# A change to a kernel

A Trainium2 kernel in raw Bass. Each change is traced through the code before it is run; then its result is given, and at the end why.

## The inputs

From the reference program:

~~~python
D_MODEL = 2048
BATCH = 1
SEQ = 512
DEPTH = 1
DEC_BATCH = 1
DEC_SEQ = 64
PAST_LEN = 512
CHUNK = 64
HEAD_DIM = 128
D_A = D_MODEL // 2
N_BLOCKS_A = D_A // HEAD_DIM
H_B = D_MODEL // 4 // HEAD_DIM
H_C = D_MODEL // 4 // HEAD_DIM
D_B = H_B * HEAD_DIM
D_C = H_C * HEAD_DIM
D_MIX = D_A + D_B + D_C
CONV_W = 4
LRU_C = 8.0
N_PREV_CHUNKS = 8
BAND = N_PREV_CHUNKS * CHUNK
REL_CLIP = 256
N_REL = 2 * REL_CLIP + 1
D_FF = 4 * D_MODEL
D_IN = 2 * D_A + 3 * D_B + 3 * D_C + H_C
SPLITS = (D_A, 2 * D_A, 2 * D_A + D_B, 2 * D_A + 2 * D_B, 2 * D_A + 3 * D_B,
          2 * D_A + 3 * D_B + D_C, 2 * D_A + 3 * D_B + 2 * D_C, 2 * D_A + 3 * D_B + 3 * D_C)
ALPHA = (2 * DEPTH) ** 0.25
BETA = (8 * DEPTH) ** -0.25
Q_BLOCK = 128
SCALE = HEAD_DIM ** -0.5
LN_EPS = 1e-5
NEG = -1e30
kernel_name = "hybrid_streaming_encoder_step"
~~~

The reference program's inputs, by name, type and shape:

~~~text
x_prompt: float32 [1, 512, 2048]
x_sample: float32 [1, 64, 2048]
state_conv: float32 [1, 1, 3, 1024]
state_lru: float32 [1, 1, 1024]
cache_band_k: float32 [1, 1, 512, 4, 128]
cache_band_v: float32 [1, 1, 512, 4, 128]
cache_fox_k: float32 [1, 1, 512, 4, 128]
cache_fox_v: float32 [1, 1, 512, 4, 128]
cache_fox_logf: float32 [1, 1, 512, 4]
w_in: float32 [1, 2048, 5124]
w_conv: float32 [1, 4, 1024]
b_conv: float32 [1, 1024]
w_rg_a: float32 [1, 8, 128, 128]
b_rg_a: float32 [1, 1024]
w_rg_x: float32 [1, 8, 128, 128]
b_rg_x: float32 [1, 1024]
lru_lambda: float32 [1, 1024]
rel_bias: float32 [1, 4, 513]
b_forget: float32 [1, 4]
g_mix: float32 [1, 2048]
w_out: float32 [1, 2048, 2048]
ln1_g: float32 [1, 2048]
ln1_b: float32 [1, 2048]
w_up: float32 [1, 2048, 8192]
w_down: float32 [1, 8192, 2048]
ln2_g: float32 [1, 2048]
ln2_b: float32 [1, 2048]
~~~

## The kernel

This version passes the check below. Parts that the changes do not touch are left out, as marked.

~~~python
import concourse.bass as bass
from concourse import mybir
from contextlib import ExitStack
F32, F32R = mybir.dt.float32, mybir.dt.float32r
ALU, ACT, AX = mybir.AluOpType, mybir.ActivationFunctionType, mybir.AxisListType
D, SEQ, DEC, PAST, HD, DA, DFF = 2048, 512, 64, 512, 128, 1024, 8192
TOK, HALF = SEQ + DEC, (SEQ + DEC) // 2
KT = D // 128
NA = DA // 128
NH = 4
CONV = 4
NREL, CLIP = 513, 256
# ... lines 13 to 18 left out
UK, UC = 8, 256
# ... lines 20 to 55 left out
def encoder_step(nc, x_prompt, x_sample, state_conv, state_lru, band_k, band_v, fox_k, fox_v, fox_logf,
# ... lines 57 to 61 left out
    with ctx:
# ... lines 63 to 105 left out
        VV = [r.sb(f"v_tile{q}", [128, 2, HALF]) for q in range(2)]
# ... lines 107 to 123 left out
        R = sb("resid", [128, KT, TOK])
# ... lines 125 to 134 left out
        F6, F5 = ([r.sb(f"x1_{n}_{p}", [128, UK, HALF], F32R) for p in ("hi", "lo")] for n in ("e6", "e1"))
# ... lines 136 to 138 left out
        HE6, HB01, HE1 = (r.sb(f"h_{n}", [128, UK, HALF]) for n in ("e6", "b01", "e1"))
# ... lines 140 to 152 left out
        S = r.sb("scores", [128, S_ALL])
# ... lines 154 to 184 left out
        F7, F3 = ([r.sb(f"x1_{n}_{p}", [128, UK, HALF], F32R) for p in ("hi", "lo")] for n in ("e7", "b11"))
# ... lines 186 to 188 left out
        HE7 = r.sb("h_e7", [128, UK, HALF])
# ... lines 190 to 239 left out
        PS = ctx.enter_context(nc.psum_tensor("psum", [128, 8, 512], F32))
# ... lines 241 to 244 left out
        HE4, HB10_E = R[:, UK:KT, 0:HALF], R[:, UK:KT, HALF:TOK]
        X1 = dict(b00=R[:, 0:UK, 0:HALF], b01=R[:, 0:UK, HALF:TOK], b10=R[:, UK:KT, 0:HALF], b11=R[:, UK:KT, HALF:TOK])
# ... lines 247 to 293 left out
        xs_out, combo = sem("x1_out"), sem("x1_combination")
        f_hi, f_lo = sem("x1_hi"), sem("x1_lo")
# ... lines 296 to 299 left out
        sig, post = sem("sigma"), sem("combined")
# ... lines 301 to 304 left out
        part_in = [sem(f"part_in{p}") for p in range(4)]
# ... lines 306 to 348 left out
        w_view = {n: w.rearrange("(k p) c -> p k c", p=128)
                  for n, w in (("in", w_in), ("out", w_out), ("up", w_up), ("down", w_down))}
# ... lines 351 to 362 left out
        def lo(dve, G, s):
            dve.wait_ge(hi_done, G * 2 + (s + 2))
            dve.tensor_tensor(WL[s][:, :, :], RAW[s][:, :, :], WH[s][:, :, :].bitcast(F32),
                              ALU.subtract).then_inc(lo_done, 1)
# ... lines 367 to 390 left out
        def up_unit(i, j, g):
            return w_view["up"][:, UK * j:UK * j + UK, bass.ds(g * (2 * UC) + UC * i, UC)]
# ... lines 393 to 418 left out
        def tile_a(su, a, n):
            t, out, first = ((VV[0], vd_out[0], 5 * su), (CQ[0], cd_out[0], 7 * su),
                             (VV[1], vd_out[1], 5 * su), (CQ[1], cd_out[1], 7 * su))[a % 4]
# ... lines 422 to 428 left out
        def _(sp):
# ... lines 430 to 469 left out
            for a in range(2 * N_SB):
                if a == 2 * N_SB - 2:
                    sp.wait_ge(combo, 4)
                    sp.wait_ge(f_lo, 6)
# ... lines 474 to 487 left out
            sp.dma_start(VV[0][:, :, :], v_rows(0)).then_inc(v_in[0], 16)
            def load_1b(it, q):
# ... lines 490 to 497 left out
                sp.dma_start(VV[1 - q][:, :, :], v_rows(g + 1)).then_inc(v_in[1 - q], 16)
# ... lines 499 to 503 left out
            def load_h_next(su):
                sp.wait_ge(unit_done, phase_a(su - 1) + 7 + 3 if su else N_1B)
                sp.dma_start(HB10[:, :, :], h_factor(1, 0, su)).then_inc(part_in[3], 16)
            def load_a(su, g, n):
# ... lines 508 to 515 left out
                sp.dma_start(HE1[:, :, :], h_factor(0, 0, su)).then_inc(part_in[0], 16)
                sp.wait_ge(unit_done, n + 2 + 3)
                sp.dma_start(HE7[:, :, :], h_factor(1, 1, su)).then_inc(part_in[2], 16)
# ... lines 519 to 521 left out
                sp.dma_start(HB01[:, :, :], h_factor(0, 1, su)).then_inc(part_in[1], 16)
# ... lines 523 to 526 left out
                sp.dma_start(HB10_E, h_factor(1, 0, su)).then_inc(part_in[3], 16)
# ... lines 528 to 541 left out
            def load_v(su, b):
# ... lines 543 to 546 left out
                sp.dma_start(VV[b % 2][:, :, :], v_rows(g)).then_inc(v_in[b % 2], 16)
# ... lines 548 to 588 left out
            for p in range(4):
                sp.dma_start(ACC[:, 4 * p:4 * p + 4, :], XS[4 * p:4 * p + 4, :, :].rearrange("k p c -> p k c")).then_inc(part_in[p], 16)
# ... lines 591 to 593 left out
            for b in range(N_BLOCK):
# ... lines 595 to 597 left out
                sp.dma_start(R[:, 4 * b:4 * b + 4, :], YD[4 * b:4 * b + 4, :, :].rearrange("k p c -> p k c")).then_inc(part_in[b], 16)
# ... lines 599 to 613 left out
        def _(act):
# ... lines 615 to 812 left out
            def hi_1a(a):
                buf, landed, count = raw_1a(a)
                act.wait_ge(landed, count)
# ... lines 816 to 848 left out
            def snapshot(it, q):
# ... lines 850 to 854 left out
                act.activation(VV[q][:, 0, :], PS[:, 0, 0:HALF], ACT.Copy).then_inc(snap, 1)
                act.wait_ge(unit_done, g * 2 + (N_1A + 3))
                act.activation(VV[q][:, 1, :], PS[:, 1, 0:HALF], ACT.Copy).then_inc(snap, 1)
                act.wait_ge(snap, g * 2 + 2)
                act.dma_start(v_rows(g), VV[q][:, :, :]).then_inc(va_out[q], 16)
            for g in range(N_SB):
# ... lines 861 to 867 left out
                elif g == 9:
                    act.wait_ge(combo, 1)
# ... lines 870 to 872 left out
                elif g == 13:
                    act.wait_ge(combo, 4)
                    act.wait_ge(f_lo, 5)
# ... lines 876 to 887 left out
                elif g == 9:
                    act.wait_ge(combo, 2)
                    factor_hi(F7, X1["b01"])
                elif g == 11:
                    act.wait_ge(combo, 3)
# ... lines 893 to 905 left out
            def hi_a(su, a):
                buf, landed, count = raw_a(su, a)
                act.wait_ge(landed, count)
                act.wait_ge(unit_done, phase_a(su) + a + 1)
                act.activation(WH[a % 2][:, :, :], buf[:, :, :], ACT.Copy).then_inc(hi_done, 1)
            def f2_hi(su):
                act.wait_ge(part_in[3], 16 * (2 * su + 1))
                factor_hi(F2, HB10[:, :, :])
            def superblock(g, n, q, up=True, f2=None, then=None):
# ... lines 915 to 917 left out
                if isinstance(then, int):
                    act.wait_ge(lo_done, n + 3 + 3)
                    act.wait_ge(part_in[0], 16 * (then + 1))
                    factor_hi(F1, HE1[:, :, :])
                if up:
                    act.wait_ge(post, g * 6 + 9)
# ... lines 924 to 929 left out
                else:
                    hi_a(then, 0)
                    act.wait_ge(part_in[2], 16 * (then + 1))
                    act.wait_ge(unit_done, n + 3 + 3)
                    factor_hi(F3, HE7[:, :, :])
                if f2 is not None:
                    f2_hi(f2)
                if up:
                    act.wait_ge(post, g * 6 + 11)
# ... lines 939 to 949 left out
                if up:
                    act.wait_ge(post, g * 6 + 12)
                    squared(VV[q], -1.0)
                    act.dma_start(h_rows(1, g)[:, :, 0:HALF], VV[q][:, :, :]).then_inc(v_out[q], 16)
# ... lines 954 to 964 left out
            def first_products(su):
                A = phase_a(su)
                g, _ = sb_down(su, 0)
                for a in range(8):
# ... lines 969 to 978 left out
                    if a == 1:
                        act.wait_ge(combo, 4 * su + 5)
                        factor_hi(F7, HE7[:, :, :])
                    elif a == 2:
                        act.wait_ge(combo, 4 * su + 6)
                        factor_hi(F6, HE6[:, :, :])
                    elif a == 3:
                        act.wait_ge(combo, 4 * su + 7)
                        factor_hi(F5, HE1[:, :, :])
                    elif a == 4:
                        act.wait_ge(combo, 4 * su + 8)
                        factor_hi(F4, HE4)
# ... lines 991 to 994 left out
            for su in range(N_SUPER):
                first_products(su)
                for b in range(N_BLOCK):
                    g, n = sb_down(su, b)
                    then = None if b < N_BLOCK - 1 else su + 1 if su + 1 < N_SUPER else "plain"
                    superblock(g, n, b % 2, up=False, f2=su + 1 if b == 2 and su + 1 < N_SUPER else None, then=then)
# ... lines 1001 to 1030 left out
        def _(dve):
            chain = Chain(dve, dve_c)
            for s, n in ((lo_done, 2), (hi_done, 1), (unit_done, 2), (ev[0], 1), (ev[1], 1), (stg_out[0], 16), (stg_out[1], 16), (kv_out[0], 64),
                         (kv_out[1], 64), (pv_done, 2), (yv, 1), (tp, 4), (bf_done, 1),
                         (va_out[0], 16), (va_out[1], 16), (ca_out[0], 16), (ca_out[1], 16), (c_out[0], 16), (c_out[1], 16),
                         (v_out[1], 16), (post, 6), (d_ev[0], 1), (d_ev[1], 1)):
                dve.sem_inc(s, n)
            chain(dve.memset(eps[:, :], EPS))
            def x_lo(k):
                dve.wait_ge(xh_done, k + 1)
                at = 1024 * (2 + k % 2)
                dve.tensor_tensor(XL[:, k, 0:TOK], PSF[:, at:at + TOK], XH[:, k, :].bitcast(F32),
                                  ALU.subtract).then_inc(xl_done, 1)
# ... lines 1044 to 1057 left out
            dve.tensor_tensor(WF8[:, :, NH:2 * NH], FRAW[:, :, :], WF8[:, :, 0:NH].bitcast(F32), ALU.subtract).then_inc(wf_lo, 1)
            lo(dve, 1, 0)
            dve.wait_ge(vec_done, 2)
            chain(dve.tensor_scalar(half_b[:, 0, :], VT1[:, 88:96], 0.5, None, ALU.mult))
            chain(dve.tensor_scalar(half_b[:, 1, :], VT2[:, 0:8], 0.5, None, ALU.mult))
# ... lines 1063 to 1071 left out
            for z, e, u, ln, out in cases:
                chain(dve.tensor_scalar(u, u, 1.0, None, ALU.subtract))
# ... lines 1074 to 1076 left out
                chain(dve.tensor_tensor(u, u, e, ALU.mult))
                chain(dve.tensor_tensor(ln, ln, u, ALU.mult))
                chain(dve.scalar_tensor_tensor(out, z, 0.0, ln, ALU.min, ALU.subtract))
            chain(dve.tensor_scalar(c_sp[:, 0, :], LZ[:, 3, :], 4.0, None, ALU.mult))
            chain(dve.tensor_scalar(c_sp[:, 1, :], LZ[:, 3, :], -4.0, None, ALU.mult))
            dve.wait_ge(vec_done, 3)
            chain(dve.memset(ZB[:, :], 1.0))
            chain(dve.tensor_tensor_scan(FP[:, 0:SEQ], ZB[:, 0:SEQ], ZT[:, 0:SEQ], 0.0, ALU.mult, ALU.add))
            chain(dve.tensor_tensor_scan(FS[:, 0:PAST], ZB[:, 0:PAST], CL[:, :], 0.0, ALU.mult, ALU.add))
            dve.tensor_tensor_scan(FS[:, PAST:], ZB[:, 0:DEC], ZT[:, SEQ:], FS[:, PAST - 1:PAST], ALU.mult, ALU.add)\
# ... lines 1087 to 1094 left out
            with dve.Fori(0, NA) as i:
# ... lines 1096 to 1099 left out
                chain(dve.tensor_scalar(XC[:, :], xa[:, 0:CW], tap(0), BC[:, bass.ds(i, 1)], ALU.mult, ALU.add))
                for j in range(1, CONV - 1):
                    chain(dve.scalar_tensor_tensor(XC[:, :], xa[:, j:j + CW], tap(j), XC[:, :], ALU.mult, ALU.add))
                j = CONV - 1
                dve.scalar_tensor_tensor(XC[:, :], xa[:, j:j + CW], tap(j), XC[:, :], ALU.mult, ALU.add).then_inc(conv_done, 1)
                lo(dve, i + (G_B + 1), 0)
                dve.wait_ge(ti_done, i + 1)
                chain(dve.scalar_tensor_tensor(UX[:, :], TI[:, :], 1.0, XC[:, :], ALU.add, ALU.mult))
                dve.wait_ge(a2_done, i + 1)
                dve.scalar_tensor_tensor(T1[:, :], HS[:, :], 1.0, T1[:, :], ALU.add, ALU.mult).then_inc(m2_done, 1)
                dve.wait_ge(th_done, i + 1)
                dve.scalar_tensor_tensor(GG[:, :], TH[:, :], 1.0, g, ALU.add, ALU.mult)
                dve.wait_ge(sq_fix, i + 1)
                chain(dve.tensor_tensor(UX[:, :], UX[:, :], T1[:, :], ALU.mult))
                dve.tensor_tensor_scan(HS[:, 0:SEQ], AA[:, 0:SEQ], UX[:, 0:SEQ], 0.0, ALU.mult, ALU.add)
                chain(dve.tensor_tensor_scan(HS[:, SEQ:TOK], AA[:, S_AT:S_AT + DEC], UX[:, S_AT:S_AT + DEC],
                                             H0[:, bass.ds(i, 1)], ALU.mult, ALU.add))
                dve.scalar_tensor_tensor(g, HS[:, 0:TOK], 0.5, GG[:, :], ALU.mult, ALU.mult).then_inc(y_done, 1)
# ... lines 1118 to 1124 left out
            for k in range(NA):
                dve.scalar_tensor_tensor(YF[:, k, :], YF[:, k, :], GM[:, k:k + 1], SSA[:, :], ALU.mult, ALU.mult).then_inc(ya_done, 1)
# ... lines 1127 to 1129 left out
            for k in range(KT):
                dve.wait_ge(r_alpha, k + 1)
                dve.scalar_tensor_tensor(R[:, k, 0:TOK], XH[:, k, :].bitcast(F32), ALPHA, R[:, k, 0:TOK], ALU.mult, ALU.add).then_inc(r_init, 1)
                if 0 <= k - 2 < NA:
                    dve.wait_ge(yh_done, k - 1)
                    dve.tensor_tensor(YL[:, k - 2, :], YF[:, k - 2, :], YH[:, k - 2, :].bitcast(F32), ALU.subtract).then_inc(y_ready, 1)
            dve.wait_ge(r_init, KT)
            dve.wait_ge(m_done, 1)
            def head(q, it, par):
# ... lines 1139 to 1141 left out
                def score(i):
# ... lines 1143 to 1151 left out
                    chain(dve.scalar_tensor_tensor(tile_s(i, n), src, SCALE, bias, ALU.mult, ALU.add))
                    dve.tensor_reduce(small[0:n, i, 0:1], tile_s(i, n), AX.X, ALU.max, negate=True).then_inc(mx, 1)
                def normalise(i):
# ... lines 1155 to 1157 left out
                    dve.tensor_scalar(tile_s(i, n), tile_s(i, n), small[0:n, i, 2:3], None, ALU.mult).then_inc(pn, 1)
# ... lines 1159 to 1187 left out
            def y_lo(k):
                dve.wait_ge(yh_done, k + 1)
                dve.tensor_tensor(YL[:, k, :], YF[:, k, :], YH[:, k, :].bitcast(F32), ALU.subtract).then_inc(y_ready, 1)
            for k in range(NA, KT):
# ... lines 1192 to 1195 left out
                dve.scalar_tensor_tensor(YF[:, k, :], YF[:, k, :], GM[:, k:k + 1], n[:, :], ALU.mult, ALU.mult).then_inc(y_g, 1)
# ... lines 1197 to 1208 left out
            def centre(p, h):
                dve.wait_ge(ln_mean, h + 1)
                t = quarter(p, h)
                dve.scalar_tensor_tensor(t, wide(PS[:, 4, 0:HALF]), -1.0 / D, t, ALU.mult, ALU.add).then_inc(ln_xc, 1)
# ... lines 1213 to 1226 left out
            def scaled(p, h):
                t = quarter(p, h)
                dve.tensor_tensor(t, t, wide(RS[:, :]), ALU.mult).then_inc(ln_scaled, 1)
            def factor_lo(F, src, n):
                dve.wait_ge(f_hi, n)
                dve.tensor_tensor(F[1][:, :, :], src, F[0][:, :, :].bitcast(F32), ALU.subtract).then_inc(f_lo, 1)
# ... lines 1233 to 1247 left out
            def lo_1b(n, par, src):
                dve.wait_ge(hi_done, n + 2)
                dve.tensor_tensor(WL[par][:, :, :], src[:, :, :], WH[par][:, :, :].bitcast(F32), ALU.subtract).then_inc(lo_done, 1)
            def lo_1a(a):
                buf, _, _ = raw_1a(a)
                dve.wait_ge(hi_done, N_1A + a + 2)
                dve.tensor_tensor(WL[a % 2][:, :, :], buf[:, :, :], WH[a % 2][:, :, :].bitcast(F32), ALU.subtract).then_inc(lo_done, 1)
# ... lines 1255 to 1285 left out
                elif v == 12:
                    scaled(2, 0)
                elif v == 13:
                    factor_lo(F1, X1["b00"], 1)
                elif v == 14:
                    factor_lo(F2, X1["b10"], 2)
            for a in range(2 * N_SB):
                g = a // 2
                if a == 2 * N_SB - 1:
                    dve.wait_ge(unit_done, N_1B + 1)
                    sigma1(0, 0)
                    sigma2(0, 0)
                if a % 2:
                    dve.wait_ge(unit_done, N_1A + a + 3)
                    dve.wait_ge(snap, a + 1)
                    dve.wait_ge(ca_out[g % 2], g // 2 * 16 + 16)
                    dve.tensor_tensor(CQ[g % 2][:, :, :], PS[:, 2:4, 0:HALF], VV[g % 2][:, :, :], ALU.add).then_inc(c00_add, 1)
                if a < 2 * N_SB - 2:
                    lo_1a(a + 2)
                if a == 0:
                    for m in range(2):
                        dve.wait_ge(o_ev[m], 16)
                    dve.tensor_tensor(SQ[0][:, :, :], R[:, 0:UK, HALF:TOK], R[:, UK:KT, HALF:TOK], ALU.add).then_inc(ln_sum, 1)
                elif a == 1:
                    dve.wait_ge(ln_sum, KT + 1)
                    t = SQ[0][:, 0:4, :]
                    dve.tensor_tensor(t, t, SQ[0][:, 4:8, :], ALU.add).then_inc(ln_sum, 1)
                elif a in (3, 4):
                    for p in (2 * (a - 3), 2 * (a - 3) + 1):
                        centre(p, 1)
                elif a == 6:
                    fold(SQ[0], 4, 0, 1)
                elif a == 7:
                    fold(SQ[1], 4, 1, 1)
                    join(1)
                elif a == 10:
                    rstd(1)
                    scaled(0, 1)
                elif a == 11:
                    scaled(1, 1)
                    scaled(2, 1)
                elif a == 12:
                    scaled(3, 1)
                elif a == 17:
                    dve.wait_ge(x1_done, 2 * KT)
                    dve.wait_ge(xs_out, 32)
                    dve.tensor_tensor(X1["b00"], X1["b00"], X1["b01"], ALU.subtract).then_inc(combo, 1)
                    dve.wait_ge(combo, 1)
                elif a == 18:
                    dve.tensor_tensor(X1["b01"], X1["b11"], X1["b01"], ALU.subtract).then_inc(combo, 1)
                    dve.wait_ge(combo, 2)
                elif a == 19:
                    factor_lo(F5, X1["b00"], 3)
                elif a == 20:
                    factor_lo(F7, X1["b01"], 4)
                elif a == 21:
                    factor_lo(F3, X1["b11"], 5)
                elif a == 22:
                    dve.wait_ge(f_lo, 3)
                    dve.scalar_tensor_tensor(X1["b00"], X1["b00"], -1.0, X1["b11"], ALU.mult, ALU.subtract).then_inc(combo, 1)
                    dve.wait_ge(combo, 3)
                elif a == 24:
                    factor_lo(F6, X1["b00"], 6)
                elif a == 25:
                    dve.scalar_tensor_tensor(X1["b10"], X1["b00"], -1.0, X1["b10"], ALU.mult, ALU.subtract).then_inc(combo, 1)
                    dve.wait_ge(combo, 4)
                elif a == 27:
                    factor_lo(F4, X1["b10"], 7)
            def h_remainder(c, par, p):
                dve.wait_ge(h_hi, c * 4 + (p + 1))
                t = slice(2 * p, 2 * p + 2)
                dve.tensor_tensor(HB[par][1][:, t, :], HR[par][:, t, :], HB[par][0][:, t, :].bitcast(F32),
                                  ALU.subtract).then_inc(h_ready, 1)
            def lo_a(su, a):
                buf, _, _ = raw_a(su, a)
                dve.wait_ge(hi_done, phase_a(su) + a + 2)
                dve.tensor_tensor(WL[a % 2][:, :, :], buf[:, :, :], WH[a % 2][:, :, :].bitcast(F32), ALU.subtract).then_inc(lo_done, 1)
            def factor_rest(F, raw, n):
                dve.wait_ge(f_hi, n)
                dve.tensor_tensor(F[1][:, :, :], raw[:, :, :], F[0][:, :, :].bitcast(F32), ALU.subtract).then_inc(f_lo, 1)
# ... lines 1366 to 1372 stand in the diff
                dve.wait_ge(unit_done, n + 1 + 3)
                dve.wait_ge(post, g * 6 + 7)
                dve.wait_ge(*c_wait[0])
                dve.tensor_tensor(CQ[0][:, :, :], PS[:, 2:4, 0:HALF], VV[q][:, :, :], ALU.add).then_inc(post, 1)
                dve.wait_ge(sig, g * 4 + 4)
                lo_1b(n + 3, 1 - q, SIG2)
                if then is None:
                    dve.wait_ge(lo_done, n + 2 + 3)
                    sigma1(g + 1, 1 - q)
                dve.wait_ge(unit_done, n + 2 + 3)
                dve.wait_ge(post, g * 6 + 8)
                dve.wait_ge(*c_wait[1])
                if up:
                    dve.tensor_tensor(CQ[1][:, :, :], PS[:, 4:6, 0:HALF], CQ[0][:, :, :], ALU.add).then_inc(post, 1)
                else:
                    dve.scalar_tensor_tensor(CQ[1][:, :, :], PS[:, 4:6, 0:HALF], -1.0, CQ[0][:, :, :], ALU.mult, ALU.subtract).then_inc(post, 1)
                dve.tensor_tensor(VV[q][:, :, :], PS[:, 4:6, 0:HALF], VV[q][:, :, :], ALU.add).then_inc(post, 1)
                if then is None:
                    dve.wait_ge(lo_done, n + 3 + 3)
                    sigma2(g + 1, 1 - q)
                lo_1b(n + 4, q, S11[q])
                dve.wait_ge(unit_done, n + 3 + 3)
                dve.wait_ge(post, g * 6 + 9)
                dve.tensor_tensor(CQ[0][:, :, :], PS[:, 6:8, 0:HALF], CQ[0][:, :, :], ALU.add).then_inc(post, 1)
                if then is None:
                    dve.wait_ge(sig, g * 4 + 6)
                    lo_1b(n + 5, 1 - q, SIG2)
                elif then == "plain":
                    lo(dve, G_D, 0)
                    for p in range(4):
                        h_remainder(0, 0, p)
                else:
                    lo_a(then, 0)
                    factor_rest(F1, HE1, 7 * then + 9)
                if f2 is not None:
                    factor_rest(F2, HB10, 7 * f2 + 8)
                dve.wait_ge(unit_done, n + 4 + 3)
                dve.wait_ge(post, g * 6 + 10)
                if up:
                    dve.tensor_tensor(VV[q][:, :, :], PS[:, 2:4, 0:HALF], VV[q][:, :, :], ALU.add).then_inc(post, 1)
                else:
                    dve.scalar_tensor_tensor(VV[q][:, :, :], PS[:, 2:4, 0:HALF], -1.0, VV[q][:, :, :], ALU.mult, ALU.subtract).then_inc(post, 1)
                if then is None:
                    sigma3(g + 1, 1 - q)
                    lo_1b(n + 6, q, S10[q])
                elif then == "plain":
                    lo(dve, G_D, 1)
                else:
                    lo_a(then, 1)
                    factor_rest(F3, HE7, 7 * then + 10)
            dve.wait_ge(sig, 2)
            lo_1b(N_1B, 0, SIG2)
            sigma3(0, 0)
            lo_1b(N_1B + 1, 1, S10[1])
            for q in range(2):
                dve.wait_ge(ca_out[q], 16 * (N_SB // 2 + 1))
            def superblock_up(it, q, **kw):
                g = it * 2 + q
                superblock(g, unit_1b(g, 0), q, it * 16 + 16, [(c, g * 16 + 16) for c in c_out], **kw)
            with dve.Fori(0, N_SB // 2 - 1) as it:
                for q in range(2):
# ... lines 1434 to 1465 stand in the diff
                        dve.wait_ge(unit_done, A + 4 + 3)
                        sigma1(g, 0)
                        sigma2(g, 0)
                    elif a == 6:
# ... lines 1470 to 1478 stand in the diff
                for b in range(N_BLOCK):
                    g, n = sb_down(su, b)
                    then = None if b < N_BLOCK - 1 else su + 1 if su + 1 < N_SUPER else "plain"
                    superblock(g, n, b % 2, 16 * (g // 2 + 1), [c_free(i, su, b) for i in range(2)], up=False,
                               f2=su + 1 if b == 2 and su + 1 < N_SUPER else None, then=then)
            for u in range(8):
                for m in range(2):
                    t = ACC[:, 2 * u + m, :]
                    dve.wait_ge(part_in[u // 2], 16 * ((N_SUPER if u < 6 else 2 * N_SUPER) + 2))
                    chain(dve.scalar_tensor_tensor(t, t, ALPHA, R[:, 2 * u + m, :], ALU.mult, ALU.add))
                    dve.wait_ge(*((unit_done, N_D + u + 3) if m else (d_m0, u + 1)))
                    at = halves(t)
                    dve.tensor_tensor(at, pair(m), at, ALU.add).then_inc(d_ev[m], 1)
                lo(dve, G_D + u // 2 + 1, u % 2)
                if u % 2 == 0:
                    h_remainder(1, 1, u // 2)
            def rows(t):
                return ROWS[:, t, :] if t < 4 else ROW_S[:, :]
            def n_rows(t):
                return 128 if t < 4 else DEC
            def row_stats(v):
                q, u = divmod(v, 8)
                dve.wait_ge(rows_c, v + 1)
                for t in LAST[q][2]:
                    st = dve.bn_stats(out=ST[0:n_rows(t), t, u, :], in_=rows(t)[:, UC * u:UC * u + UC])
                chain(st)
            def row_means(q):
                for t in LAST[q][2]:
                    mv = dve.bn_aggr(out=MV[0:n_rows(t), t, :], in_=ST[0:n_rows(t), t, :, :])
                mv.then_inc(stats_done, 1)
                dve.wait_ge(stats_done, q + 1)
            def gain(t):
                n = n_rows(t)
                return dve.scalar_tensor_tensor(rows(t), rows(t), MV[0:n, t, 0:1], GR[0:n, :], ALU.subtract, ALU.mult)
            def shift(t, c=slice(0, D)):
                n = n_rows(t)
                return dve.scalar_tensor_tensor(rows(t)[:, c], rows(t)[:, c], RST[0:n, t:t + 1], BR[0:n, c], ALU.mult, ALU.add)
            def row_rstd(q):
                dve.wait_ge(row_sd, q + 1)
                t0 = LAST[q][2][0]
                ins = dve.reciprocal(RST[:, t0:t0 + 2], RST[:, t0:t0 + 2])
                if q == 0:
                    ins = dve.reciprocal(RST[0:DEC, 4:5], RST[0:DEC, 4:5])
                ins.then_inc(row_rs, 1)
                dve.wait_ge(row_rs, q + 1)
            for v in range(N_LAST):
                q, u = divmod(v, 8)
                c0, c1, _ = LAST[q]
                for m in range(2):
                    dve.wait_ge(*((unit_done, N_D7 + v + 3) if m else (d_m0, 8 + v + 1)))
                    at = ACC[:, 2 * u + m, c0:c1]
                    dve.tensor_tensor(at, PS[:, 2 * m + v % 2, 0:c1 - c0], at, ALU.add).then_inc(d_ev[m], 1)
                if v < N_LAST - 2:
                    lo(dve, G_D7 + v // 2 + 1, v % 2)
                if v:
                    row_stats(v - 1)
                if v == 8:
                    row_means(0)
                elif v == 9:
                    row_rstd(0)
                    dve.wait_ge(gb_in, 32)
                    chain(gain(2))
                elif v == 10:
                    shift(2).then_inc(row_y, 1)
                elif v == 11:
                    chain(gain(3))
                elif v == 12:
                    shift(3).then_inc(row_y, 1)
                elif v == 13:
                    chain(gain(4))
                elif v == 14:
                    shift(4).then_inc(row_y, 1)
            row_stats(N_LAST - 1)
            row_means(1)
            gain(0).then_inc(row_g, 1)
            row_rstd(1)
            dve.wait_ge(row_g, 1)
            for t in range(2):
                for h in range(2):
                    shift(t, slice(D // 2 * h, D // 2 * (h + 1))).then_inc(row_y, 1)
# ... lines 1559 to 1561 left out
        def _(pool):
# ... lines 1563 to 1580 left out
            pool.dma_start(CFL[:, :, :], fox_logf.rearrange("(j p) h -> p j h", p=128)).then_inc(vec_in, 16)
            with nc.allow_non_contiguous_dma(reason="4 numbers"):
                pool.dma_start(tiny[0:NH, 0:1], b_forget.rearrange("a h -> h a")).then_inc(vec_in, 16)
            pool.wait_ge(ext_done, 1)
            pool.dma_start(EXD, EXT[:, :]).then_inc(ext_out, 16)
            pool.wait_ge(ext_out, 16)
            for h in range(NH):
                pool.dma_start(REP[h], bass.AP(tensor=EXD.tensor, offset=EW * h, ap=[[0, 128], [1, EW]])).then_inc(rep_out, 16)
            pool.wait_ge(rep_out, 16 * NH)
            for h in range(NH):
                pool.dma_start(M[:, h, :], bass.AP(tensor=REP.tensor, offset=128 * EW * h + 127, ap=[[EW - 1, 128], [1, BW]]))\
                    .then_inc(m_in, 16)
            pool.wait_ge(xl_done, KT)
            pool.wait_ge(vec_done, 2)
            chain(pool.memset(XA[:, :, 0:CONV - 1], 0.0))
            chain(pool.memset(XA[:, :, XW - 2:XW], 0.0))
            chain(pool.memset(SSA[:, :], 0.0))
            for j in range(CONV - 1):
                pool.tensor_copy(XA[:, :, S_AT + j], SC[:, 8 * j:8 * j + 8]).then_inc(xa_init, 1)
            pool.wait_ge(m_in, 16 * NH)
            pool.memset(M[0:64, :, BW - 64:BW], NEG).then_inc(m_done, 1)
            pool.wait_ge(ev[0], 5)
            pool.wait_ge(ev[1], 5)
            for j in range(CONV - 1):
                pool.tensor_copy(last[:, 8 * j:8 * j + 8], XA[:, :, SEQ + j]).then_inc(last_a, 1)
                pool.tensor_copy(last[:, 24 + 8 * j:32 + 8 * j], XA[:, :, S_AT + DEC + j]).then_inc(last_a, 1)
            pool.wait_ge(ev[0], 9)
            pool.wait_ge(ev[1], 9)
            with pool.Fori(0, NA) as i:
                chain.enter(i, 5, NA)
                g = one(YF, i)
                chain(pool.tensor_tensor(GI[:, :], g, g, ALU.mult))
                settle(pool)
                chain(pool.tensor_scalar(GI[:, :], GI[:, :], GELU1, GELU0, ALU.mult, ALU.add))
                settle(pool)
                pool.tensor_tensor(GI[:, :], GI[:, :], g, ALU.mult).then_inc(gi_done, 1)
                pool.wait_ge(a_done, i * 2 + 2)
                settle(pool)
                pool.tensor_tensor(HS[:, :], AA[:, :], AA[:, :], ALU.mult).then_inc(a2_done, 1)
                pool.wait_ge(sq_done, i + 1)
                settle(pool)
                pool.memset(T1[:, 0:1], 0.5).then_inc(sq_fix, 1)
                pool.wait_ge(y_done, i + 1)
                settle(pool)
                chain(pool.tensor_copy(last[:, bass.ds(i + 48, 1)], HS[:, SEQ - 1:SEQ]))
                chain(pool.tensor_copy(last[:, bass.ds(i + 56, 1)], HS[:, TOK - 1:TOK]))
                settle(pool)
                chain(pool.tensor_tensor(GI[:, :], g, g, ALU.mult))
                settle(pool)
                pool.tensor_tensor(SSA[:, :], SSA[:, :], GI[:, :], ALU.add).then_inc(ss_done, 1)
                pool.wait_ge(ss_done, i + 1)
                chain.leave()
            pool.dma_start(FD[:, 0:SEQ], FP[:, 0:SEQ]).then_inc(fd_out, 16)
            pool.dma_start(FD[:, SEQ:], FS[:, :]).then_inc(fd_out, 16)
            pool.wait_ge(ftc_done, 2)
            for h in range(NH):
                pool.wait_ge(fb_in, 16 * (h + 1))
                for i in range(5):
                    n = DEC if i == 4 else 128
                    src = FB[0:n, SEQ:SEQ + PAST + DEC] if i == 4 else FB[:, 0:S_LEN[i]]
                    at = BF[0:n, S_OFF[i]:S_OFF[i] + S_LEN[i]]
                    diag = BF[0:n, S_OFF[i] + S_LEN[i] - n:S_OFF[i] + S_LEN[i]]
                    pool.wait_ge(mx, 5 * (h + NH - 1) + (i + 1 if h else 5))
                    chain(pool.tensor_scalar(at, src, -1.0, FQ[0:n, i, h:h + 1], ALU.mult, ALU.add))
                    pool.affine_select(out=diag, in_=diag, compare_op=ALU.is_ge, fill=NEG, base=0,
                                       pattern=[[-1, n]], channel_multiplier=1).then_inc(bf_done, 1)
            pool.wait_ge(pv_done, 10)
            for k in range(KT):
                pool.wait_ge(o_ev[k % 2], k // 2 + 1)
                if k == 0:
                    pool.tensor_copy(NS[:, :], R[:, 0, 0:HALF]).then_inc(ln_sum, 1)
                else:
                    pool.tensor_tensor(NS[:, :], NS[:, :], R[:, k, 0:HALF], ALU.add).then_inc(ln_sum, 1)
                pool.wait_ge(ln_sum, k + 1)
            for h in range(2):
                pool.wait_ge(x1_done, KT * (h + 1))
                c = slice(HALF * h, HALF * h + HALF)
                pool.dma_start(XS.rearrange("k p c -> p k c")[:, :, c], R[:, :, c]).then_inc(xs_out, 16)
            def add_rows(b, i, l, tile, out, plain=False):
                if plain:
# ... lines 1661 to 1666 stand in the diff
                    tile, out, _ = tile_a(su, a, 0)
                    if j == 0:
                        pool.dma_start(v_rows(sb_down(su, b)[0]), tile[:, :, :]).then_inc(out, 16)
                    if a == 1:
                        _, other, stored = tile_a(su, 0, 1)
                        pool.wait_ge(other, stored)
                    elif a >= 5:
# ... lines 1674 to 1679 stand in the diff
                        pool.wait_ge(post, 6 * g + count)
                        add_rows(b, i, l, tile, out, plain=su == 0)
            pool.wait_ge(unit_done, 2 * G_D7 + 2)
            pool.wait_ge(d_ev[1], 9)
            pool.dma_start(GR[:, :], ln2_g.to_broadcast([128, D])).then_inc(gb_in, 16)
            pool.dma_start(BR[:, :], ln2_b.to_broadcast([128, D])).then_inc(gb_in, 16)
            pool.wait_ge(gb_in, 32)
            for n, t in enumerate(LAST[0][2]):
                pool.wait_ge(row_y, n + 1)
                dst, src = (y_prompt[128 * t:128 * t + 128, :], ROWS[:, t, :]) if t < 4 else (y_sample, ROW_S[:, :])
                pool.dma_start(dst, src).then_inc(out_rows_p, 16)
        @block.tensor
        def _(pe):
            pe.wait_ge(const_done, 3)
            def x_transposed(k):
                if k % (KT // 4) == 0:
                    pe.wait_ge(x_in[k // (KT // 4)], 80)
                if k >= 2:
                    pe.wait_ge(xl_done, k - 1)
                b = 4 + 2 * (k % 2)
                for t in range(4):
                    pe.transpose(PS[:, b, 128 * t:128 * t + 128], XROW[:, t, 128 * k:128 * k + 128], ident[:, :])
                pe.transpose(PS[:, b + 1, 0:DEC], XROWS[:, 128 * k:128 * k + 128], ident[0:DEC, 0:DEC]).then_inc(xt_done, 1)
            x_transposed(0)
            x_transposed(1)
            for kk in range(KT):
                s, k = divmod(kk, UK)
                pe.wait_ge(xl_done, kk + 1)
                if kk + 2 < KT:
                    x_transposed(kk + 2)
                if k == 0:
                    pe.wait_ge(lo_done, s + 3)
                for m in range(2):
                    if kk == 0:
                        pe.wait_ge(ev[m], 1)
                    mm = products(pe, m, s, k, kk, XH, XL, kk == 0, kk == KT - 1)
                    if m == 1 and k == UK - 1:
                        mm.then_inc(unit_done, 1)
                    elif m == 0 and kk == KT - 1:
                        mm.then_inc(m0_done, 1)
            pe.wait_ge(vec_in, 16 * 12)
            pe.transpose(PS[:, 6, 0:96], VR1[:, :], ident[0:96, 0:96])
            pe.transpose(PS[:, 6, 96:144], VR2[:, :], ident[0:48, 0:48])
            for j in range(4):
                t = pe.transpose(PS[0:NH, 7, 128 * j:128 * j + 128], CFL[:, j, :], ident[:, :])
            t.then_inc(vec_t, 1)
            pe.wait_ge(wf_lo, 1)
            for n, x in enumerate((XH, XL)):
                for k in range(KT):
                    w = FW[:, 2 * NH * k:2 * NH * k + 128]
                    pe.matmul(PS[:, 4, 0:F_SPLIT], w, x[:, k, 0:F_SPLIT], start=(n + k == 0), stop=(n * k == KT - 1))
                    mm = pe.matmul(PS[:, 5, 0:TOK - F_SPLIT], w, x[:, k, F_SPLIT:TOK], start=(n + k == 0), stop=(n * k == KT - 1))
            mm.then_inc(z_mm, 1)
            def z_total():
                pe.wait_ge(z_copy, 1)
                pe.matmul(PS[0:NH, 4, 0:F_SPLIT], SUM8[:, :], Z8[:, 0:F_SPLIT], start=True, stop=True)
                pe.matmul(PS[0:NH, 5, 0:TOK - F_SPLIT], SUM8[:, :], Z8[:, F_SPLIT:TOK], start=True, stop=True).then_inc(z_sum, 1)
            group(pe, 1, [(ev[m], 2) for m in range(2)], XH, XL, after_a=z_total)
            with pe.Fori(2, 8) as i:
                group(pe, i + G_A, [(ev[m], i + (G_A + 1)) for m in range(2)], XH, XL)
            pe.wait_ge(f_done, 1)
            for t in range(4):
                pe.transpose(PS[:, 7, 4 * t:4 * t + 4], ZT[:, 128 * t:128 * t + 128], ident[0:NH, 0:NH])
                pe.transpose(PS[:, 7, 20 + 4 * t:24 + 4 * t], FP[:, 128 * t:128 * t + 128], ident[0:NH, 0:NH])
            pe.transpose(PS[0:DEC, 7, 16:20], ZT[:, SEQ:TOK], ident[0:NH, 0:NH])
            pe.transpose(PS[0:DEC, 7, 36:40], FS[:, PAST:PAST + DEC], ident[0:NH, 0:NH]).then_inc(ft_done, 1)
            with pe.Fori(0, NA) as i:
                def gates():
                    pe.wait_ge(ftc_done, 2)
                    pe.wait_ge(gw_in, i * 32 + 32)
                    pe.wait_ge(conv_done, i + 1)
                    for b, w in ((4, WRA), (6, WRX)):
                        for h in range(2):
                            g = pe.matmul(PS[:, b + h, 0:CW // 2], w[:, :], XC[:, CW // 2 * h:CW // 2 * (h + 1)],
                                          start=True, stop=True)
                    g.then_inc(gate_done, 1)
                group(pe, i + G_B, [(ev[m], i + (G_B + 1)) for m in range(2)], XH, XL, after_a=gates)
            def plain(i):
                group(pe, i + G_B, [(ev[m], i + (G_B + 1)) for m in range(2)], XH, XL)
            with pe.Fori(NA, 10) as i:
# ... lines 1760 to 1884 left out
            def half_group(it, q):
                g = it * 2 + q
                for s, F in enumerate((F1, F2)):
                    pe.wait_ge(lo_done, g * 2 + (N_1A + s + 3))
                    if isinstance(it, int) and g == 0:
                        pe.wait_ge(f_lo, s + 1)
# ... lines 1891 to 1909 left out
            def superblock(g, n, q, su=None, b=0):
                for j, (F, bank, before) in enumerate(((F6, 0, 1), (F5, 2, 6), (F7, 4, 4), (F3, 6, 5), (F4, 2, 8))):
                    pe.wait_ge(lo_done, n + j + 3)
                    if su is not None and b == 0:
                        pe.wait_ge(f_lo, su * 7 + (12, 13, 13, 13, 14)[j])
                        if j in (2, 3):
                            pe.wait_ge(snap, su * 8 + (2 * N_SB + 5 + j))
                    pe.wait_ge(post, g * 6 + before)
# ... lines 1918 to 1920 left out
            pe.wait_ge(f_lo, 7)
# ... lines 1922 to 1925 left out
            def first_products(su):
                for a, (j, b) in enumerate(P_A):
                    pe.wait_ge(lo_done, su * U_SUPER + (N_S + a + 3))
                    if a < 2:
                        pe.wait_ge(f_lo, su * 7 + (8 + a))
                        pe.wait_ge(post, su * (6 * N_BLOCK) + (6 * (N_SB - 1) + 10 + a))
# ... lines 1932 to 1940 left out
            pe.wait_ge(post, 6 * N_ALL + 6)
# ... lines 1942 to 2009 left out
~~~

## The check

Each version is built for the chip and then run in the instruction-level simulator with its race detector on. The run must end, and the outputs must be finite and agree with the reference within bounds. A version can fail by a data race, a semaphore race, a deadlock, NaN or inf, wrong values, a read of memory that it has not written, or a refusal by the build. The simulator fills memory that was never written with NaN and refuses most reads of bytes that still belong to an earlier tile. The race detector takes semaphore waits and drains, with what follows from them, as order. Queue order serves between TensorE's matmuls and transposes, except in the row-tile case below; on another engine it does not order a compute instruction's write after an earlier compute instruction's read, whatever the distance. It also counts as data races, when nothing orders them, two engines on one PSUM bank and 32-partition quadrant, reads included; two matmuls from different row tiles of one tiling mode into one bank and quadrant; and two Pool instructions in which different Q7 cores both read or both write the same 16 partitions, the cores being counted from each operand's start partition. A wait on an engine's compute instruction covers its earlier compute instructions. Most reads of SBUF or PSUM bytes last written under another tensor's name are refused, padding included.

## Change 1, to the kernel above

~~~diff
--- before.py
+++ after.py
@@ -1366,7 +1366,7 @@
             def superblock(g, n, q, v_count, c_wait, up=True, f2=None, then=None):
                 dve.wait_ge(unit_done, n + 3)
                 dve.wait_ge(v_in[q], v_count)
-                dve.tensor_tensor(VV[q][:, :, :], PS[:, 0:2, 0:HALF], VV[q][:, :, :], ALU.add).then_inc(post, 1)
+                dve.tensor_tensor(VV[q][:, :, :], VV[q][:, :, :], PS[:, 0:2, 0:HALF], ALU.add if up else ALU.subtract).then_inc(post, 1)
                 dve.wait_ge(lo_done, n + 3)
                 sigma4(g, q)
                 lo_1b(n + 2, q, S10[q])
@@ -1434,32 +1434,17 @@
                     superblock_up(it, q)
             superblock_up(N_SB // 2 - 1, 0, f2=0)
             superblock_up(N_SB // 2 - 1, 1, then=0)
-            def combine(out, a, b, count, minus=False):
-                if minus:
-                    dve.scalar_tensor_tensor(out, a, -1.0, b, ALU.mult, ALU.subtract).then_inc(combo, 1)
-                else:
-                    dve.tensor_tensor(out, a, b, ALU.subtract).then_inc(combo, 1)
-                dve.wait_ge(combo, count)
             def first_products(su):
                 A = phase_a(su)
                 g, _ = sb_down(su, 0)
-                e1, e6, e7, b01 = (t[:, :, :] for t in (HE1, HE6, HE7, HB01))
                 for a in range(8):
                     if a < 6:
                         lo_a(su, a + 2)
-                    if a == 0:
-                        dve.wait_ge(f_lo, 7 * su + 10)
-                        dve.wait_ge(part_in[1], 16 * (su + 1))
-                        combine(e7, e7, b01, 4 * su + 5)
-                    elif a == 1:
-                        combine(e6, e7, e1, 4 * su + 6, minus=True)
-                    elif a == 2:
-                        combine(e1, e1, b01, 4 * su + 7)
+                    if a == 2:
+                        dve.wait_ge(combo, 4 * su + 6)
                         factor_rest(F7, HE7, 7 * su + 11)
-                    elif a == 3:
-                        dve.wait_ge(part_in[3], 16 * (2 * su + 2))
-                        combine(HE4, e6, HB10_E, 4 * su + 8, minus=True)
                     elif a == 4:
+                        dve.wait_ge(combo, 4 * su + 8)
                         factor_rest(F6, HE6, 7 * su + 12)
                         factor_rest(F5, HE1, 7 * su + 13)
                     elif a == 5:
@@ -1470,9 +1455,10 @@
                         dve.wait_ge(sig, 4 * g + 2)
                         lo_1b(A + 8, 0, SIG2)
                         dve.wait_ge(f_hi, 7 * su + 14)
+                        dve.wait_ge(combo, 4 * su + 8)
                         dve.tensor_tensor(F4[1], HE4, F4[0].bitcast(F32), ALU.subtract).then_inc(f_lo, 1)
                         sigma3(g, 0)
-                    else:
+                    elif a == 7:
                         lo_1b(A + 9, 1, S10[1])
             for su in range(N_SUPER):
                 first_products(su)
@@ -1661,6 +1647,10 @@
                     pool.dma_start(y_rows(b, i, l), tile[:, :, :]).then_inc(out, 16)
                 else:
                     pool.dma_start(y_rows(b, i, l), tile[:, :, :], accum_op=ALU.add).then_inc(out, 16)
+            def combine(out, a, b, op, count):
+                pool.tensor_tensor(out, a, b, op).then_inc(combo, 1)
+                pool.wait_ge(combo, count)
+            e1, e6, e7, b01 = (t[:, :, :] for t in (HE1, HE6, HE7, HB01))
             for su in range(N_SUPER):
                 for a, (j, b) in enumerate(P_A):
                     pool.wait_ge(snap, 2 * N_SB + 8 * su + a + 1)
@@ -1674,6 +1664,17 @@
                         _, other, stored = tile_a(su, a - 3, 3 if a == 7 else 2)
                         pool.wait_ge(other, stored)
                     add_rows(b, 0, 0, tile, out, plain=su == 0 and a in (0, 2, 3, 4))
+                    if a == 0:
+                        pool.wait_ge(f_lo, 7 * su + 10)
+                        pool.wait_ge(part_in[1], 16 * (su + 1))
+                        combine(e7, e7, b01, ALU.subtract, 4 * su + 5)
+                    elif a == 1:
+                        combine(e6, e7, e1, ALU.add, 4 * su + 6)
+                    elif a == 2:
+                        combine(e1, e1, b01, ALU.subtract, 4 * su + 7)
+                    elif a == 3:
+                        pool.wait_ge(part_in[3], 16 * (2 * su + 2))
+                        combine(HE4, e6, HB10_E, ALU.subtract, 4 * su + 8)
                 for b in range(N_BLOCK):
                     g, _ = sb_down(su, b)
                     for count, i, l, tile, out in ((9, 1, 1, CQ[1], cd_out[1]), (11, 0, 1, CQ[0], cd_out[0]), (12, 1, 0, VV[b % 2], vd_out[b % 2])):
~~~

### Trace

1. The diff, hunk by hunk.
 - DVE `superblock`: the first `post` instruction becomes `VV[q] + PS[:, 0:2]` when `up`, and `VV[q] - PS[:, 0:2]` otherwise. Banks 0 and 1.
 - DVE `first_products`: `combine` is removed with its `f_lo`, `part_in[1]` and `part_in[3]` waits. Waits on `combo` are added at a = 2 and a = 4.
 - DVE a = 6 gains a `combo` wait; `else` becomes `elif a == 7`.
 - Pool: a new `combine` with add and subtract on `HE1, HE6, HE7, HB01, HE4, HB10_E`.
 - Pool loop: four calls at a = 0..3 with waits on `f_lo`, `part_in[1]` and `part_in[3]`, incrementing `combo`.

2. Do the signs agree? Formerly e7' = e7 - b01, e6' = -e7' - e1, e1' = e1 - b01, and HE4' = -e6' - HB10_E. Now e6'' = e7' + e1 = -e6', and HE4'' = e6'' - HB10_E = -e6' - HB10_E, which equals the old HE4'. HE7 and HE1 get the same values, and e6 still reads e1 before e1 is overwritten. Only F6 is negated.

3. Where does F6 land? PE `superblock` lists `(F6, 0, 1), (F5, 2, 6), (F7, 4, 4), (F3, 6, 5), (F4, 2, 8)`, so F6 goes to banks 0 and 1 alone. These are read by the changed line only: VV - (-old) = VV + old when `up=False`. The down calls pass `up=False`. `superblock_up` passes only `f2` or `then`, so `up` stays True; there F6 comes from the unchanged a = 22 line, and the add remains. `P_A` has eight entries (j, b) over four blocks, and its `f_lo` waits are 8 and 9, F2 and F1 by the DVE counts; the product lines themselves are left out. The values agree.

4. Legality. The Pool operands are all SBUF fp32: `HE4` and `HB10_E` are slices of `R` with 128 partitions. The Trainium skill's PSUM page forbids GpSimd any PSUM operand; none is one. The DVE line has one PSUM input, now second, and one SBUF input, which that page allows. Every Pool operand starts at partition 0, so core k stays on its own 16 partitions.

5. Who writes the bytes that Pool reads? For su = 0, a = 0 the wait is `f_lo` ≥ 10. The DVE issued F2 as 8, F1 as 9 and F3 as 10, each after `f_hi`. ACT took F1 after `part_in[0]`, F3 after `part_in[2]` and F2 after `part_in[3]`. HE1 and HE7 have therefore landed. HB01 is covered by `part_in[1]` ≥ 16, and HB10_E by `part_in[3]` ≥ 32, since HB10 gave the first 16. For su = 1 the numbers are 17, 32 and 64. HE6 is written before it is read.

6. Could the old readers still be busy when Pool writes? HE7's readers for F3 and HE1's for F1 end by `f_lo` = 7su + 10. The previous su's F6, F5 and F4 ended at `f_lo` counts up to 7su + 7. For su = 0, HE4 is `X1["b10"]`, last read under that name for F4 at `f_lo` 7; the XS stores of `R` were waited with `xs_out` 32 at a = 17. No writer is loose against these reads.

7. Pool against itself: the second combine reads e7, and the third overwrites e1, which the second read. `pool.wait_ge(combo, count)` follows each, so the waits order them rather than the queue.

8. Consumers. ACT reads HE7 after 4su + 5, HE6 after + 6, HE1 after + 7 and HE4 after + 8, in unchanged lines. On the DVE, F7 follows + 6, F6 and F5 follow + 8, and F4 follows + 8. HE1 is written at + 7, so F5's wait covers it. Pool reads HE7 at + 6 alongside ACT's read; in SBUF, from two different engines, two reads do not race.

9. Is `combo` now a semaphore race with two incrementing engines? The DVE makes 1 to 4 and waits for 4 before later work. Pool makes 5 only after `f_lo` 10, which follows in DVE order. ACT's wait for 4 precedes its F4 work, whose `f_hi` leads to `f_lo` 7. SP's wait for 4 precedes its later loads, including the one behind `part_in[1]`. After that Pool alone increments, one at a time. For su = 1, Pool's 9 needs `f_lo` 17, after the DVE's wait for 8 and after ACT's `f_hi` work. Ordered.

10. Is a `part_in[3]` or `f_lo` increment unordered with Pool's new waits? The next HB10 load waits `unit_done` ≥ phase_a(su) + 10, the completion of product a = 7. That product needs `lo_a(su, 7)`, issued at a = 5, after the DVE's wait for `combo` 4su + 8 at a = 4. Pool's `part_in[3]` wait comes before that increment, so the next load is behind it. `f_lo` 7su + 11 is incremented at a = 2 after `combo` + 6, hence after Pool's `f_lo` wait. `part_in[1]` for the next su is loaded in a later superblock; its exact wait is left out, but the loads there sit in `load_a` for the following su, and `load_a`'s printed waits are on later units.

11. Can the new cross waits lock? ACT at a = 1 needs `combo` + 5, hence Pool's a = 0 and `snap` + 1, which ACT produces for product 0. The snapshot lines in ACT `first_products` are left out; taken in loop order, snapshot 0 precedes the a = 1 wait. The DVE at a = 2 has already issued `lo_a` 0 to 4, so products 0 and 1 can finish, and Pool's a = 1 waits only for `snap` + 2 and for a = 0's store. ACT's a = 4 wait needs Pool a = 3, `snap` + 4, and product 3, whose remainder the DVE issued at a = 1. The DVE's a = 4 wait also needs Pool a = 3 only; `lo_a(6)` stands before it. Pool waits for stores at a = 1 and a ≥ 5, not at 2 or 3. HB10_E is loaded in `load_a`. No cycle appears in printed lines.

12. Later overwrites: the next HE1, HE7, HB01 and HB10_E loads come behind superblock units that need F5 to F4, so behind `combo` + 8. The removed `part_in` waits gave the DVE nothing else: its other reads of HB10, HE1 and HE7 go through `f_hi`, and the final ACC wait on `part_in` is its own. At a = 7 `elif` covers the same trip as `else`.

13. Weighing: signs, operand rules, data order and semaphore order hold. The riskiest new access is Pool's in-place write of HE1 at `combo` + 7, closed by the wait after the e6 combine and by `f_lo` 7su + 10. The residual doubt is the left-out snapshot position. The forecast is a pass.

Verdict before the run: it passes the check (chance of passing: 85 in 100).

### Result

The version passed the check. It also gave the right result on a Trainium2 chip.

## Why change 1 passed

A near version failed with a data race:

~~~text
RaceCondition: Single-core race (core 0)
WRITE(x1_e7_lo) without proper synchronization with prior op READ(h_e7) which is Pool instruction #192, but this WRITE is only synchronized with Pool instructions through #189.
Prior Instruction I-5659 :  PL TensorTensor out=[dt.float32@h_e6_set:[[2304, 128], [1, 2304]]] in=[dt.float32@h_e7_set:[[2304, 128], [1, 2304]], dt.float32@h_e1_set:[[2304, 128], [1, 2304]]] op=AluOpType.add  update:S[x1_combination]++1
[cut]
~~~

From that version to this one:

~~~diff
--- before.py
+++ after.py
@@ -1442,6 +1442,8 @@
                         lo_a(su, a + 2)
                     if a == 2:
+                        dve.wait_ge(combo, 4 * su + 6)
                         factor_rest(F7, HE7, 7 * su + 11)
                     elif a == 4:
+                        dve.wait_ge(combo, 4 * su + 8)
                         factor_rest(F6, HE6, 7 * su + 12)
                         factor_rest(F5, HE1, 7 * su + 13)
~~~

The easiest place to break it is the second Pool call, `combine(e6, e7, e1, ALU.add, 4 * su + 6)`, which reads HE7. ACT starts F7 at `act.wait_ge(combo, 4 * su + 5)`, before that read is known to be over. The DVE remainder behind ACT's `f_hi` would then know only of Pool's first combine. `dve.wait_ge(combo, 4 * su + 6)` in front of `factor_rest(F7, HE7, 7 * su + 11)` makes the DVE wait for the second.

The near version lacks that line. Its message sets WRITE(x1_e7_lo), the low half of F7, against READ(h_e7) by the Pool add, ordered only through Pool #189, not #192. A write to one name conflicts with a read of the other, so x1_e7_lo and h_e7 very likely share bytes; the layout lines are left out. The rule behind the message: a write over bytes that another engine has read must be synchronized with that read, here by a wait covering it.

The second added line, `dve.wait_ge(combo, 4 * su + 8)`, likely guards HE6's bytes, which `combine(HE4, e6, HB10_E, ALU.subtract, 4 * su + 8)` reads last, while ACT's HE6 step, whose `f_hi` the F6 remainder awaits, waits only for + 6 (the near version lacks this line too; no run shown lacks it alone). F6's changed sign is undone by `ALU.add if up else ALU.subtract`.

The trace in hindsight. The forecast was right. Step 8 decided it: "F7 follows + 6, F6 and F5 follow + 8" are the waits that the near version lacked. It did not see that F7's low half is a write over bytes that Pool reads; "two reads do not race" is true here but covers only ACT. Step 11 rested on a guess at the left-out snapshot position, and steps 10 and 12 on load waits that are left out in part; the simulator pass settles these for the checker. The riskiest access named at the end, Pool's write of HE1, was not where the near version failed.

To carry over. When in-place combinations move to another engine, check each later write of a split's low half against the moved reads of its source, since the two may share bytes. A wait inherited through a third engine may reach only an earlier combination.
